# A change to a kernel

A Trainium2 kernel in raw Bass. Each change is traced through the code before it is run; then its result is given, and at the end why.

## The inputs

From the reference program:

~~~python
D_MODEL = 1024
BATCH = 1
SEQ = 512
DEPTH = 1
D_RWKV = D_MODEL
RWKV_HEAD = 64
RWKV_HEADS = D_RWKV // RWKV_HEAD
LORA_W = 64
LORA_A = 64
LORA_G = 128
DECAY_SCALE = math.exp(-0.5)
GN_EPS = 64e-5
D_CONV = D_MODEL
CONV_WIDTH = 31
N_EXPERTS = 64
TOP_K = 8
N_GROUPS = 8
TOPK_GROUPS = 4
D_EXPERT = 256
D_SHARED = 256
ROUTED_SCALE = 2.5
MOE_BLOCK = 1024
N_BRANCH = 2
LN_EPS = 1e-5
RW_SPLITS = (D_RWKV, D_RWKV, D_RWKV, LORA_W, LORA_W, LORA_A, LORA_A, LORA_G)
RW_COLS = sum(RW_SPLITS)
P_TOTAL = RW_COLS + 2 * D_CONV + N_BRANCH * D_MODEL
kernel_name = "hybrid_rwkv7_conformer_moe_encoder"
_drawn_inputs = setup_inputs
def setup_inputs(seed: int = 0) -> dict:
    key = jax.random.key(seed)
    ks = iter(jax.random.split(key, 48))
    L, D, E, F, Fs = DEPTH, D_MODEL, N_EXPERTS, D_EXPERT, D_SHARED
    beta = (8.0 * DEPTH) ** -0.25
    nrm = lambda shape, s: jax.random.normal(next(ks), shape, jnp.float32) * s
    uni = lambda shape, lo, hi: jax.random.uniform(next(ks), shape, jnp.float32, lo, hi)
    gain = lambda shape: 1.0 + nrm(shape, 0.05)
    return {
        "x": nrm((BATCH, SEQ, D), 1.0),
        "c": nrm((BATCH, D), 1.0),
        "ada_w": nrm((L, D, 6 * D), 0.5 * D ** -0.5),
        "ada_b": nrm((L, 6 * D), 0.02),
        "w_in": nrm((L, D, P_TOTAL), D ** -0.5),
        "shift_mu": uni((L, 2, RW_COLS), 0.0, 0.5),
        "w0": uni((L, 2, D_RWKV), -5.0, 1.0),
        "w_up": nrm((L, 2, LORA_W, D_RWKV), 0.1),
        "a0": nrm((L, 2, D_RWKV), 0.2),
        "a_up": nrm((L, 2, LORA_A, D_RWKV), 0.5 * LORA_A ** -0.5),
        "g_up": nrm((L, LORA_G, D_RWKV), LORA_G ** -0.5),
        "k_k": 0.85 + nrm((L, D_RWKV), 0.05),
        "k_a": gain((L, D_RWKV)),
        "r_k": nrm((L, RWKV_HEADS, RWKV_HEAD), 0.1),
        "lnx_w": gain((L, D_RWKV)),
        "lnx_b": nrm((L, D_RWKV), 0.02),
        "conv_w": nrm((L, CONV_WIDTH, D_CONV), CONV_WIDTH ** -0.5),
        "conv_b": nrm((L, D_CONV), 0.02),
        "cnorm_w": gain((L, D_CONV)),
        "cnorm_b": nrm((L, D_CONV), 0.02),
        "cpw_w": nrm((L, D_CONV, D), beta * D_CONV ** -0.5),
        "cpw_b": nrm((L, D), 0.02),
        "gate_b": nrm((L, N_BRANCH, D), 0.1),
        "w_o": nrm((L, D, D), beta * D ** -0.5),
        "ln1_w": gain((L, D)),
        "ln1_b": nrm((L, D), 0.02),
        "router_w": nrm((L, D, E), D ** -0.5),
        "router_b": nrm((L, E), 0.01),
        "exp_gate": nrm((L, E, D, F), D ** -0.5),
        "exp_up": nrm((L, E, D, F), D ** -0.5),
        "exp_down": nrm((L, E, F, D), beta * F ** -0.5),
        "sh_gate": nrm((L, D, Fs), D ** -0.5),
        "sh_up": nrm((L, D, Fs), D ** -0.5),
        "sh_down": nrm((L, Fs, D), beta * Fs ** -0.5),
        "ln2_w": gain((L, D)),
        "ln2_b": nrm((L, D), 0.02),
    }
def setup_inputs(seed=0):
    import zlib
    import numpy as np
    out = dict(_drawn_inputs(seed))
    spreads = {}
    factors = {'lnx_b': 2.804, 'conv_b': 2.867, 'cnorm_b': 3.016, 'ln2_b': 2.943, 'cnorm_w': 2.823}
    for name, (base, spread) in spreads.items():
        noise = np.random.default_rng([zlib.crc32(name.encode()), seed]).standard_normal(out[name].shape)
        drawn = base * np.exp(spread * noise) if base else spread * noise
        out[name] = __import__('jax').numpy.asarray(drawn.astype(out[name].dtype))
    for name, factor in factors.items():
        out[name] = (out[name] * factor).astype(out[name].dtype)
    return out
~~~

## The kernel

This version passes the check below. Parts that the changes do not touch are left out, as marked.

~~~python
from contextlib import ExitStack
import math
import concourse.bass as bass
from concourse import mybir
F32 = mybir.dt.float32
I32 = mybir.dt.int32
F32R = mybir.dt.float32r
ALU = mybir.AluOpType
ACT = mybir.ActivationFunctionType
AX_X = mybir.AxisListType.X
P = 128
T = 512
D = 1024
# ... lines 14 to 26 left out
    def __init__(self, eng, sem, held=None):
        self.eng, self.sem, self.n, self.trip, self.held = eng, sem, 0, 0, held
# ... lines 29 to 33 left out
    def mark(self, ins):
        ins.then_inc(self.sem, 1)
        self.n += 1
    def wait(self, but=0):
# ... lines 38 to 44 left out
class Scope:
# ... lines 46 to 51 left out
    def sb(self, name, shape, dt=F32):
        return self.ctx.enter_context(self.nc.sbuf_tensor(f"{self.stage}_{name}", list(shape), dt))
    def ps(self, name, shape=(P, 512)):
        return self.ctx.enter_context(self.nc.psum_tensor(f"{self.stage}_{name}", list(shape), F32))
    def sem(self, name):
        self.sems.append(self.nc.alloc_semaphore(f"{self.stage}_{name}"))
        return self.sems[-1]
HD = 64
C = 64
# ... lines 61 to 63 left out
def scan_masks(nc, g, ch, mlow, mup, mg):
    sum64, mean64, cmask = (g[n] for n in ("sum64", "mean64", "cmask"))
    def keep(ap, base, pattern, mult, op=ALU.is_ge):
        ch(nc.gpsimd.affine_select(out=ap, in_=ap, compare_op=op, fill=0.0, base=base, pattern=pattern,
                                   channel_multiplier=mult))
# ... lines 69 to 72 left out
    def blocks(ap, b):
# ... lines 74 to 107 left out
N_COLS, N_PAR = 6, 7
def modulation_and_norm(nc, g, x, c, ada_w, ada_b, shift_mu, conv_w, conv_b, cnorm_w, cnorm_b, cpw_b, gate_b,
                        w0, a0, k_k, k_a, r_k, lnx_w, lnx_b, w_in):
    with ExitStack() as ctx:
# ... lines 112 to 140 left out
        silu_done, mod_done, var_done, std_done, xn_done, tp_done, tp_used, dve, masks = (s.sem(n) for n in (
# ... lines 142 to 240 left out
        def _(v):
# ... lines 242 to 251 left out
            par = tp[1][:, 0:N_PAR * KC].rearrange("p (n k) -> p k n", n=N_PAR)
            ch.mark(nc.vector.tensor_scalar(g["par"][:, :, 0:4], par[:, :, 0:4], 0.5, None, ALU.mult))
            ch.mark(nc.vector.tensor_copy(g["par"][:, :, 4], par[:, :, 4]))
            ch.mark(nc.vector.tensor_scalar(g["par"][:, :, 5], par[:, :, 5], 0.5, None, ALU.mult))
            ch.mark(nc.vector.tensor_scalar(g["par"][:, :, 6], par[:, :, 5], -0.5, 1.0, ALU.mult, ALU.add))
            ch(nc.vector.tensor_copy(g["par"][:, :, 7], par[:, :, 6]))
# ... lines 258 to 312 left out
RAW, SPLIT, BANKS_P, N_ST = 5, 4, 5, 4
# ... lines 314 to 334 left out
def projections_and_conv(nc, g, ada_w, ada_b, w_in, cpw_w, w_up, a_up):
    with ExitStack() as ctx:
# ... lines 337 to 343 left out
        lo, inb0, wst0, GC, kk0, kd0, sq0, par = (g[n] for n in ("lo", "inb0", "wst0", "GC", "kk0", "kd", "sq", "par"))
        QR, KB = [g["QR0"], g["QR1"]], [g["KB0"], g["KB1"]]
# ... lines 346 to 360 left out
        eL, nrm = free8[6], free8[7]
        sq2 = g["sq"]
# ... lines 363 to 366 left out
        stored = [s.sem(f"stored{i}") for i in range(N_ST)]
# ... lines 368 to 371 left out
        S = {n: s.sem(n) for n in names}
# ... lines 373 to 436 left out
        def _(pool):
            ch = Chain(pool, S["pchain"])
            def v3(ap):
                return ap.rearrange("p (n c) -> p n c", c=C)
            def decay_and_rate(d):
# ... lines 442 to 452 left out
                if d == 0:
                    pool.wait_ge(S["kk_rn"], 1)
                    pool.wait_ge(S["kk_done"], 1)
                    ch(nc.gpsimd.tensor_tensor(kk0, kk0, nrm, ALU.mult))
                ch(nc.gpsimd.tensor_tensor(ta[d], ta[d], kk0, ALU.mult))
            def keys(d):
                pool.wait_ge(S["exps"], d + 1)
                ch.mark(nc.gpsimd.tensor_tensor(QR[d][:, 0], v3(kk0), v3(tw[d]), ALU.mult))
                ch.mark(nc.gpsimd.tensor_tensor(QR[d][:, 1], v3(inb0[:, 0]), v3(eL if d == 0 else tw[d]), ALU.mult))
                ch.mark(nc.gpsimd.tensor_tensor(KB[d][:, 1], v3(ta[d]), v3(Ls[d]), ALU.mult))
                ch(nc.gpsimd.tensor_tensor(KB[d][:, 0], v3(kd0[:, d]), v3(Ls[d]), ALU.mult))
# ... lines 464 to 467 left out
        def _(pe):
# ... lines 469 to 507 left out
            def norm_kk():
                pe.wait_ge(S["kk_sq"], 1)
                pe.wait_ge(S["part_done"], KC)
                nc.tensor.matmul(pmod[:], g["sum64"][:], sq2).then_inc(S["ss_done"], 1)
# ... lines 512 to 544 left out
        def _(act):
            def high(n):
# ... lines 547 to 549 left out
                nc.scalar.activation(w_hi[:, n % SPLIT], w[:, n % RAW], ACT.Copy).then_inc(S["w_high"], 1)
            def evict(n):
                kind, i = TILES[n]
                src, out = bank[n % BANKS_P][:], taken[n % BANKS_P]
                act.wait_ge(S["tile_done"], n + 1)
                if kind == "hb":
                    if i >= 2:
                        wait_taken(act, n - 3)
                    nc.scalar.activation(sg[:, i % 2], src, ACT.Sigmoid).then_inc(out, 1)
                elif kind == "ga":
                    nc.scalar.activation(wait_stored(act, n), src, ACT.Sigmoid, bias=cols[:, 4, i:i + 1]).then_inc(out, 1)
                elif kind == "gb":
                    nc.scalar.activation(gb[:, i], src, ACT.Sigmoid, bias=cols[:, 5, i:i + 1]).then_inc(out, 1)
                elif kind in RKV or kind == "lora":
                    tile = TILE0[kind] + i
                    nc.scalar.activation(wait_stored(act, n), src, ACT.Copy, scale=mu[:, 2, tile:tile + 1]).then_inc(S["base_done"], 1)
            def read_part(c):
# ... lines 567 to 569 left out
                nc.scalar.activation(part[:, c % 2], pmod[:], ACT.Copy).then_inc(S["part_done"], 1)
            def squares():
                for k in range(KC):
                    act.wait_ge(S["cent"], k + 1)
                    nc.scalar.activation(hsq[:, k], hc[:, k], ACT.Square).then_inc(S["sq_done"], 1)
# ... lines 575 to 582 left out
            def high_h():
                act.wait_ge(S["tile_done"], N_U)
                for k in range(KC):
                    act.wait_ge(S["silu"], k + 1)
                    nc.scalar.activation(u_hi[:, k], hc[:, k], ACT.Copy).then_inc(S["h_high"], 1)
            ch = Chain(act, S["achain"])
            def squares_kk():
                act.wait_ge(S["inb_in"], 48)
                act.wait_ge(S["mod_done"], KC)
                nc.scalar.activation(kk0, inb0[:, 1], ACT.Copy, scale=par[:, 0, 4:5]).then_inc(S["kk_done"], 1)
                nc.scalar.activation(sq2, inb0[:, 1], ACT.Square, scale=par[:, 0, 4:5]).then_inc(S["kk_sq"], 1)
# ... lines 594 to 597 left out
            def tanh_parts(d):
                act.wait_ge(S["zw"], 2 * d + 2)
                nc.scalar.activation(tw[d], pmod[:], ACT.Tanh, scale=0.5, bias=par[:, 0, d:d + 1]).then_inc(S["th"], 1)
                nc.scalar.activation(ta[d], prow[:], ACT.Tanh, scale=0.5, bias=par[:, 0, 2 + d:3 + d]).then_inc(S["th"], 1)
            def exps(d):
# ... lines 603 to 608 left out
                nc.scalar.activation(Ls[d], Ls[d], ACT.Exp, scale=-1.0).then_inc(S["exps"], 1)
# ... lines 610 to 643 left out
        def _(v):
# ... lines 645 to 651 left out
            def evict(n):
                kind, i = TILES[n]
                src, out = bank[n % BANKS_P], taken[n % BANKS_P]
                if kind == "ha":
                    v.wait_ge(S["tile_done"], n + 1)
                    wait_taken(v, n - 1)
                    nc.vector.tensor_tensor(hp[:, i, PAD:PAD + T], src[:], sg[:, i % 2], ALU.mult).then_inc(out, 1)
# ... lines 659 to 665 left out
                elif kind == "cpw":
                    v.wait_ge(S["tile_done"], n + 1)
                    nc.vector.scalar_tensor_tensor(wait_stored(v, n), src[:], cols[:, 3, i:i + 1], gb[:, i],
                                                   ALU.add, ALU.mult).then_inc(out, 1)
            def taps(count):
                for _ in range(count):
# ... lines 672 to 677 left out
                    src = hp[:, k, j:j + T]
# ... lines 679 to 739 left out
def constants(nc, g):
    with ExitStack() as ctx:
        s = Scope(nc, ctx, "const")
        ms, done = s.sem("ms"), s.sem("done")
        block = ctx.enter_context(nc.Block())
        @block.gpsimd
        def _(pool):
# ... lines 747 to 751 left out
            nc.gpsimd.memset(g["mean1024"][:], 1.0 / D).then_inc(done, 1)
# ... lines 753 to 757 left out
NCH = T // C
PAIRS = D // P
JOBS = 2 * PAIRS
# ... lines 761 to 763 left out
QUAD = NCH // 2
UNITS = 2
QS = 4
RAS = 3
BL = 16
NB = C // BL
HEADS = [slice(h * HD, (h + 1) * HD) for h in range(2)]
# ... lines 771 to 781 stand in the diff
def fills(J, at):
    for name, k in FILL[J % 2][at]:
        if name == "Z":
            n, k, end = J - 1, k, JOBS
        elif name in BY_PAIR:
            n, k, end = J // 2 + k, 0, PAIRS
        else:
            n, k, end = J + k, 0, JOBS
# ... lines 790 to 793 left out
class UnitUses:
    def __init__(self):
        self.use, self.of, self.taken = {}, {}, 0
        self.take(FIRST)
        for J in range(JOBS):
# ... lines 799 to 801 left out
            self.take(fills(J, "F"))
# ... lines 803 to 805 left out
        self.take([("MEAN", PAIRS - 1, 0), ("VAR", PAIRS - 1, 0), ("DV", PAIRS - 1, 0)])
    def take(self, keys):
        for key in keys:
            if key[0] != "Z":
                self.use[key] = (self.taken % UNITS, self.taken // UNITS)
                self.of[self.use[key]] = key
                self.taken += 1
def rwkv(nc, g, w_up, a_up, g_up):
    plan = UnitUses()
# ... lines 815 to 821 stand in the diff
        par, lnx = g["par"], g["lnx"]
        kk = [g["kk0"], s.sb("kk1", [P, T])]
        sq, sq2 = g["sq"], s.sb("sq2", [P, T])
        nrm, rn, dev, rd = (s.sb(n, [P, QUAD, 2]) for n in ("nrm", "rn", "dev", "rd"))
        tw, ta, lw, Ls, Es = (s.sb(n, [P, T]) for n in ("tw", "ta", "lw", "Ls", "Es"))
        eE, eN, eL = (s.sb(n, [P, T]) for n in ("eE", "eN", "eL"))
        kd = g["kd"]
        bb = s.sb("bb", [P, T])
        bon = [s.sb(f"bon{i}", [P, T]) for i in range(3)]
        gbuf = [s.sb(f"gbuf{i}", [P, T]) for i in range(2)]
        GC = g["GC"]
        QR = [g[f"QR{i}"] for i in range(3)] + [s.sb("QR3", [P, 2, NCH, C])]
        KB = [g[f"KB{i}"] for i in range(3)] + [s.sb("KB3", [P, 2, NCH, C])]
        RAs = [s.sb(f"RA{i}", [P, NCH, C]) for i in range(RAS)]
        RAT = s.sb("RAT", [P, NCH, C])
        RBs = [s.sb(f"RB{i}", [P, NCH, 2, C]) for i in range(QS)]
# ... lines 838 to 846 left out
        yf, fsq, yn = (s.sb(n, [P, T]) for n in ("yf", "fsq", "yn"))
        fin = [s.sb(f"fin{i}", [P, 2, T]) for i in range(2)]
        mlow, mup, mg, side, eye, sum64, mean64, cmask = (g[n] for n in MASKS)
        unit = [s.ps(f"unit{i}", (P, 2, 512)) for i in range(UNITS)]
        sbank, ybank, tbank, xbank = (s.ps(n) for n in ("sbank", "ybank", "tbank", "xbank"))
        X = xbank[:, 0:BL * BL].rearrange("p (i j) -> p i j", i=BL)
        full = [s.sem(f"full{i}") for i in range(UNITS)]
        free = [s.sem(f"free{i}") for i in range(UNITS)]
        names = """gst_ready kk_sq th logw scanned edone kk_done exps
            bd_ready masks unit_mat zeroed cleared ra_read rat_ready dumped blocks solved stored landed0 landed1 start_ready u_full u_read t_full tn_ready tt_ready t5a t5d ac_dve
# ... lines 857 to 863 stand in the diff
            return a.broadcast_to([P, n] + list(ap.shape[1:]))
        def flat(ap):
            return ap.rearrange("p a t -> p (a t)")
        def wait_full(eng, key):
            u, n = uses[key]
            eng.wait_ge(full[u], n + 1)
            return unit[u]
# ... lines 871 to 875 left out
        def rows_of(image, d, c):
            return bass.AP(image.tensor, d * IMAGE + c * NB * CORNER, [[C, HD], [PLANE, NCH], [1, C]])
        def corners_of(image, first, n):
            return bass.AP(image.tensor, first * CORNER, [[CORNER, n], [C, BL], [1, BL]])
        def per_head(ap):
            return ap.rearrange("p (h c) -> p h c", h=2)[:, :, 0]
        @block.sync
        def _(sp):
# ... lines 884 to 896 stand in the diff
            def load_gate(p):
                if p >= 1:
                    wait_read(sp, ("G", p - 1, 0))
                sp.dma_start(gst[:], g_up[0, :, p * P:(p + 1) * P]).then_inc(S["gst_ready"], 16)
            def load_fin(p):
                if p >= 2:
# ... lines 903 to 909 stand in the diff
                else:
                    sp.wait_ge(S["rat_ready"], s + 1)
                    src = RAT
                if s >= 1:
# ... lines 914 to 919 stand in the diff
                sp.dma_start(XR[HEADS[d]], corners_of(g["gram"], d * HD, HD)).then_inc(S["blocks"], 16)
            def to_images(s):
                if s == 0:
                    sp.wait_ge(S["cleared"], 64)
                else:
                    sp.wait_ge(S["landed0"], 32 * s)
                    sp.wait_ge(S["landed1"], 32 * s)
                sp.wait_ge(S["solved"], s + 1)
                sp.dma_start(corners_of(g["solved"], 0, P), XS[:]).then_inc(S["stored"], 16)
                sp.wait_ge(S["stored"], 16 * (s + 1))
                if s >= 1:
                    wait_full(sp, ("AC", 2 * (s - 1), 0))
                for c in range(2):
                    sp.dma_start(land[0][HEADS[c]], rows_of(g["solved"], 0, c)).then_inc(S["landed0"], 16)
                if s >= 1:
                    sp.wait_ge(S["u_full"], 4 * s - 1)
# ... lines 936 to 957 stand in the diff
                to_images(p + 1)
            load_fin(PAIRS - 1)
        @block.gpsimd
        def _(pool):
            ch = Chain(pool, S["pchain"])
            def v3(ap):
                return ap.rearrange("p (n c) -> p n c", c=C)
            def decay_and_rate(q):
                p, d = divmod(q, 2)
                pool.wait_ge(S["th"], q + 1)
# ... lines 968 to 981 stand in the diff
                kp, Qq, Kq = kk[p % 2], QR[q % QS], KB[q % QS]
                if d == 0:
                    wait_read(pool, ("KN", p, 0))
                ch(nc.gpsimd.tensor_tensor(bb[:], bb[:], kp[:], ALU.mult))
                if q >= QS:
                    wait_read(pool, ("PR", q - QS, 0))
# ... lines 988 to 999 stand in the diff
                pool.wait_ge(fin_ready[p % 2], 32 * (p // 2 + 1))
                nc.gpsimd.tensor_tensor(gbuf[p % 2][:], gbuf[p % 2][:], fin[p % 2][:, 0], ALU.mult).then_inc(S["gm_done"], 1)
            def level_masks():
                for d, (low, high) in enumerate(((mlow, mup), (mup, mlow))):
# ... lines 1004 to 1010 left out
                pool.sem_inc(S["masks"], 1)
            nc.gpsimd.memset(U[:], 0.0).then_inc(S["zeroed"], 1)
            for done in ("logw", "edone", "bd_ready"):
                pool.sem_inc(S[done], 2)
            pool.sem_inc(S["rkk"], 1)
            ch(nc.gpsimd.memset(I16[:], 0.0))
            nc.gpsimd.affine_select(out=I16[:], in_=I16[:], compare_op=ALU.not_equal, fill=1.0, base=0,
                                    pattern=[[1, BL], [-1, BL]], channel_multiplier=0).then_inc(S["unit_mat"], 1)
# ... lines 1019 to 1037 stand in the diff
                u, n = uses[key]
                if n > 0:
                    pe.wait_ge(free[u], n)
                    name, k, _ = plan.of[u, n - 1]
                    if name == "AC":
                        pe.wait_ge(S["ac_dve"], k + 1)
# ... lines 1044 to 1052 left out
            def low_rank(key):
                q = key[1]
                p, d = divmod(q, 2)
                pe.wait_ge(wst_ready[p % 2], 64 * (p // 2 + 1))
# ... lines 1057 to 1063 left out
            def norm_kk(key):
                pe.wait_ge(S["kk_sq"], key[1] + 1)
# ... lines 1066 to 1078 left out
            def spread(key):
                name, p, _ = key
                pe.wait_ge(S["rn_ready" if name == "KN" else "rd_ready"], p if name == "KN" else p + 1)
                o, src = begin(key), rn if name == "KN" else rd
                for b in range(QUAD):
                    for h in range(2):
                        ins = mm(o[HEADS[h], 0, b * P:(b + 1) * P], src[:, b, h:h + 1].broadcast_to([P, HD]), g["ident"][:])
                end(ins, key)
            def bonus(key):
                pe.wait_ge(S["rkk"], key[1] + 1)
                end(mm(begin(key)[:, 0], sum64[:], sq[:]), key)
# ... lines 1090 to 1092 left out
            def gram(key):
                name, q, _ = key
                of = 1 if name == "GB" else 0
                pe.wait_ge(S["bd_ready"], q + 1)
                o = begin(key)
                for i, h, c in crossed():
                    hs, n = HEADS[h], 2 * i + c
                    ins = mm(o[HEADS[c], h, i * P:(i + 1) * P], KB[q % QS][hs, of, n], QR[q % QS][hs, 0:2, n])
                end(ins, key)
            def turn(key):
# ... lines 1103 to 1113 stand in the diff
            def values(key):
                _, J, _ = key
                wait_read(pe, ("TV", J - J % 2, 0))
                wait_read(pe, ("GK", J, 0))
                o = begin(key)
                for n in range(NCH):
                    for cs in HEADS:
                        ins = mm(o[cs, 0, n * C:(n + 1) * C], MKs[J % 2][cs, n, 0], Vtm[cs, n])
                end(ins, key)
            def off_product(J, level):
                if level == 0:
                    pe.wait_ge(S["start_ready"], J + 1)
                    pe.wait_ge(S["t5a"], J)
                    pe.wait_ge(S["t5d"], J)
                else:
                    pe.wait_ge(S["tn_ready"], J + 1)
# ... lines 1130 to 1133 left out
                ins.then_inc(S["u_full"], 1)
            def step_inverse(J, level):
                pe.wait_ge(S["u_read"], 2 * J + level + 1)
# ... lines 1137 to 1139 left out
                ins.then_inc(S["t_full"], 1)
            def apply_inverse(J):
                key = ("AC", J, 0)
                pe.wait_ge(S["t5a"], J + 1)
                pe.wait_ge(S["t5d"], J + 1)
                wait_read(pe, ("TQ", J, 0))
                wait_read(pe, ("MV", J, 0))
# ... lines 1147 to 1152 left out
            def read_out(J):
                key = ("PR", J, 0)
                wait_read(pe, ("AC", J, 0))
                pe.wait_ge(S["ac_dve"], J + 1)
                wait_read(pe, ("TB", J, 0))
                wait_read(pe, ("GB", J, 0))
# ... lines 1159 to 1208 left out
            for J in range(JOBS):
# ... lines 1210 to 1223 left out
                wait_read(pe, ("TK", J, 0))
# ... lines 1225 to 1229 left out
                fill(J, "H")
                pe.wait_ge(S["ys_done"], J + 1)
                sums(J, 1).then_inc(S["s_full"], 1)
                fill(J, "I")
            for n in range(1, NCH):
                state(JOBS - 1, n)
            mean(("MEAN", PAIRS - 1, 0))
            variance(("VAR", PAIRS - 1, 0))
            spread(("DV", PAIRS - 1, 0))
        @block.scalar
        def _(act):
            ch = Chain(act, S["achain"])
# ... lines 1242 to 1250 stand in the diff
                act.wait_ge(S["edone"], q)
                o = wait_full(act, key)
                ch.mark(nc.scalar.activation(tw[:], o[:, 0], ACT.Tanh, scale=0.5, bias=par[:, p, d:d + 1]))
                now_read(nc.scalar.activation(ta[:], o[:, 1], ACT.Tanh, scale=0.5, bias=par[:, p, 2 + d:3 + d]), key)
# ... lines 1255 to 1257 left out
            def exps(q):
                act.wait_ge(S["edone"], q + 1)
                ch.mark(nc.scalar.activation(eE[:], Es[:], ACT.Exp))
                ch.mark(nc.scalar.activation(eN[:], Ls[:], ACT.Exp, scale=-1.0))
                if q % 2 == 0:
                    ch.mark(nc.scalar.activation(eL[:], Ls[:], ACT.Exp))
# ... lines 1264 to 1266 left out
            def gram_half(key):
                q = key[1]
                o = wait_full(act, key)[:].rearrange("p h (i a t) -> p h i a t", i=QUAD, a=2)
                nc.scalar.activation(RAs[q % RAS][:].rearrange("p (h i) t -> p h i t", h=2), o[:, :, :, 0], ACT.Copy).then_inc(S["ra_read"], 1)
            def last_level(J):
                act.wait_ge(S["t_full"], 2 * J + 2)
                d = J % 2
                rows, cs = slice(d * HALF_C, (d + 1) * HALF_C), slice((1 - d) * HALF_C, (2 - d) * HALF_C)
                nc.scalar.activation(Tts[d][rows, :, cs], tbank[rows].rearrange("p (n t) -> p n t", n=NCH)[:, :, cs], ACT.Copy).then_inc(S["t5a"], 1)
            def by_head(o):
                return o[:, 0].rearrange("p (i h t) -> p h i t", i=QUAD, h=2)
            def next_state(J, n):
                c = order(J % 2)[n]
                act.wait_ge(S["s_full"], 7 * J + n + 1)
                nc.scalar.activation(Sb[:, (n + 1) % 2], sbank[:, c * C:(c + 1) * C], ACT.Copy,
                                     scale=GC[:, J % 8, c:c + 1]).then_inc(S["s_ready"], 1)
            def square_centred(p):
                act.wait_ge(S["cent"], p + 1)
                nc.scalar.activation(fsq[:], yf[:], ACT.Square).then_inc(S["squared"], 1)
            def root(key):
                o = wait_full(act, key)
                src = o[:, 0, 0:2 * QUAD].rearrange("p (b h) -> p b h", h=2)
# ... lines 1289 to 1297 left out
            def read(key):
# ... lines 1299 to 1307 left out
                elif name == "MV":
                    copied(key, W[:, :, 1], wait_full(act, key)[:, 0].rearrange("p (n t) -> p n t", n=NCH), scale=-1.0)
                elif name == "TB":
                    copied(key, RBs[n % QS][:, :, 1].rearrange("p (h i) t -> p h i t", h=2), by_head(wait_full(act, key)))
                elif name in ("TV", "TK"):
                    copied(key, (Vtm if name == "TV" else Kt)[:].rearrange("p (h i) t -> p h i t", h=2), by_head(wait_full(act, key)))
                elif name == "ZW":
                    tanh_parts(key)
                elif name == "BO":
                    if n >= 3:
                        act.wait_ge(S["merged"], n - 2)
                    copied(key, bon[n % 3][:], wait_full(act, key)[:, 0])
# ... lines 1320 to 1327 left out
            read(("GB", 0, 0))
            read(("GB", 1, 0))
            squares(1)
            read(("SS", 1, 0))
            read(("ZW", 2, 0))
            read(("BO", 0, 0))
            exps(2)
            read(("ZW", 3, 0))
            for J in range(JOBS):
                p, d = divmod(J, 2)
                fill(J, "A")
                fill(J, "B")
                if d == 1 and p >= 1:
                    square_centred(p - 1)
                if J + 3 < JOBS:
                    exps(J + 3)
# ... lines 1344 to 1355 stand in the diff
                fill(J, "I")
            for n in range(1, NCH - 1):
                next_state(JOBS - 1, n)
            square_centred(PAIRS - 1)
            root(("VAR", PAIRS - 1, 0))
        @block.vector
        def _(v):
            ch = Chain(v, S["vchain"])
            v.sem_inc(S["scanned"], 2)
            def norm_inverse(p):
                wait_read(v, ("SS", p, 0))
                ch(nc.vector.tensor_scalar(nrm[:], nrm[:], 1e-12, None, ALU.max))
                nc.vector.reciprocal(rn[:], nrm[:]).then_inc(S["rn_ready"], 1)
            def inverse_deviation(p):
                wait_read(v, ("VAR", p, 0))
                nc.vector.reciprocal(rd[:], dev[:]).then_inc(S["rd_ready"], 1)
            def normed_keys(p):
                o = wait_full(v, ("KN", p, 0))
                v.wait_ge(S["kk_done"], p + 1)
                now_read(nc.vector.tensor_tensor(kk[p % 2][:], kk[p % 2][:], o[:, 0], ALU.mult), ("KN", p, 0))
# ... lines 1376 to 1380 left out
            def gram_read(key):
                name, q, _ = key
                d = q % 2
                if name == "GB":
                    v.wait_ge(S["ra_read"], q + 1)
                    o = wait_full(v, key)[:].rearrange("p h (i a t) -> p h i a t", i=QUAD, a=2)
                    ins = nc.vector.tensor_tensor(RBs[q % QS][:, :, 0].rearrange("p (h i) t -> p h i t", h=2), o[:, :, :, 1],
                                                  rep(rep(mg[:, d, 1], QUAD), 2), ALU.mult)
                else:
                    o = wait_full(v, key)
                    ins = nc.vector.tensor_tensor(MKs[d][:].rearrange("p u a t -> p u (a t)"),
                                                  o[:].rearrange("p b (i t) -> p (b i) t", i=QUAD), rep(flat(mg[:, d]), NCH), ALU.mult)
                now_read(ins, key)
            def turn_gram(q):
                nc.vector.transpose(RAT[:].rearrange("p n t -> p (n t)"), RAs[q % RAS][:].rearrange("p n t -> p (n t)")).then_inc(S["rat_ready"], 1)
            def turned(dst, src):
                return nc.vector.transpose(dst[:].rearrange("p n t -> p (n t)"), src[:].rearrange("p n t -> p (n t)"))
            def start(J):
                v.wait_ge(S[f"landed{J % 2}"], 32 * (J // 2 + 1))
                if J % 2 == 0:
                    if J > 0:
                        v.wait_ge(S["u_full"], 2 * J)
# ... lines 1403 to 1407 left out
            def solve_first(s):
                v.wait_ge(S["blocks"], 32 * (s + 1))
                ch(nc.vector.tensor_copy(X, I16[:]))
            def solve(ks):
                for k in ks:
# ... lines 1413 to 1416 left out
                    if k == 1:
                        nc.vector.tensor_copy(XS[:], X).then_inc(S["solved"], 1)
# ... lines 1419 to 1426 left out
            def merge(p, part):
# ... lines 1428 to 1431 left out
                elif part == 1:
                    v.wait_ge(S["bon_done"], p + 1)
# ... lines 1434 to 1437 left out
                else:
                    v.wait_ge(fin_ready[p % 2], 32 * (p // 2 + 1))
                    nc.vector.tensor_tensor(g["u1T"][:, p], yn[:], fin[p % 2][:, 1], ALU.add).then_inc(S["merged"], 1)
            def below(J, level):
                v.wait_ge(S["u_full"], 2 * J + level + 1)
                nc.vector.tensor_tensor(U[:], tbank[:].rearrange("p (n t) -> p n t", n=NCH),
                                        rep(mj[J % 2][:, level].rearrange("p b t -> p (b t)"), NCH), ALU.mult).then_inc(S["u_read"], 1)
            def raise_level(J):
                Tt = Tts[J % 2]
                v.wait_ge(S["t_full"], 2 * J + 1)
                nc.vector.tensor_tensor(Tt[:], Tt[:], tbank[:].rearrange("p (n t) -> p n t", n=NCH), ALU.add).then_inc(S["tt_ready"], 1)
                v.wait_ge(S["tt_ready"], J + 1)
                turned(Tn, Tt).then_inc(S["tn_ready"], 1)
            def last_level(J):
                v.wait_ge(S["t_full"], 2 * J + 2)
                d = J % 2
                rows, cs = slice(HD + d * HALF_C, HD + (d + 1) * HALF_C), slice((1 - d) * HALF_C, (2 - d) * HALF_C)
                nc.vector.tensor_copy(Tts[d][rows, :, cs], tbank[rows].rearrange("p (n t) -> p n t", n=NCH)[:, :, cs]).then_inc(S["t5d"], 1)
# ... lines 1456 to 1460 left out
            v.wait_ge(S["unit_mat"], 1)
            solve_first(0)
            solve(range(15, 9, -1))
            normed_keys(1)
# ... lines 1465 to 1467 left out
            v.wait_ge(S["masks"], 1)
            for J in range(JOBS):
                p, d = divmod(J, 2)
                merging = d == 0 and p >= 2
                solving = d == 1 and p + 1 < PAIRS
                if solving:
                    solve_first(p + 1)
                    solve(range(15, 9, -1))
                below(J, 0)
                if J + 3 < JOBS:
# ... lines 1478 to 1491 stand in the diff
                    solve((9, 8))
                below(J, 1)
                if merging:
                    merge(p - 2, 2)
# ... lines 1496 to 1502 left out
                if d == 0 and J + 3 < JOBS:
                    gram_read(("GB", J + 3, 0))
                    turn_gram(J + 3)
                if d == 1 and p >= 1:
# ... lines 1507 to 1514 stand in the diff
                nc.vector.tensor_tensor(RP[:, :, 0].rearrange("p (i b) t -> p b i t", b=2),
# ... lines 1516 to 1521 stand in the diff
                    merge(p - 1, 0)
                if d == 1 and J + 1 < JOBS:
                    start(J + 1)
            for part in range(1, 4):
                merge(PAIRS - 2, part)
            output(PAIRS - 1)
            centre(("MEAN", PAIRS - 1, 0))
            inverse_deviation(PAIRS - 1)
            for part in range(4):
                merge(PAIRS - 1, part)
E = 64
# ... lines 1533 to 1550 left out
def mix_and_route(nc, g, x, w_o, ln1_w, ln1_b, router_w, router_b, sh_gate, sh_up, sh_down):
    with ExitStack() as ctx:
# ... lines 1553 to 1574 left out
        A = s.sb("A", [P, TT, E])
# ... lines 1576 to 1578 left out
        before = s.sb("before", [P, P])
# ... lines 1580 to 1591 left out
        (u2_normed, scaled, x_in, rows_in, sh_in, mixed, mix_read, var1, std1, u2_ready, tp_done, tp_read, u2_out, cols_set,
         rt_in, h_done, gate_read, up_read, shd_in, sh_silu, logit, score, sel_done, dve, consts, a_ready,
         pos_done, pos_read, cnt_done, nb_ready, ci_done, m_ready, eb_done, x1_out, pc, acc_sem, row1) = (s.sem(n) for n in (
# ... lines 1595 to 1597 left out
        wo_in = [s.sem(f"wo_in{k}") for k in range(KC)]
# ... lines 1599 to 1650 left out
        def _(pe):
# ... lines 1652 to 1690 left out
            for t in range(TT):
# ... lines 1692 to 1694 left out
                nc.tensor.matmul(o, before[:], A[:, t], start=(t == 0), stop=True).then_inc(pos_done, 1)
# ... lines 1696 to 1807 left out
def moe(nc, g, exp_gate, exp_up, exp_down, ln2_w, ln2_b):
    with ExitStack() as ctx:
# ... lines 1810 to 1816 left out
        S_ = s.sb("S", [P, TT, P], BF16)
# ... lines 1818 to 1828 left out
        g_in, u_in, d_in, gathered, scattered, y_free = ([s.sem(f"{n}{p}") for p in range(SLOTS)] for n in (
            "g_in", "u_in", "d_in", "gathered", "scattered", "y_free"))
        (s_built, i_done, i_ready, x_zero, x_turned, x_high, x_split, w_high, w_split, h_done, silu_done, hm_done,
         h_turned, h_read, d_done, y0_read, y1_read, dch, held, rows_in) = (s.sem(n) for n in (
# ... lines 1833 to 1839 left out
        def blocks(eng, first, body, last):
# ... lines 1841 to 2100 left out
        (normed, scaled, last_ready, var_done, std_done, ready, out_ready, stored, dve, summed, paired) = (s.sem(n) for n in (
            "normed scaled last_ready var_done std_done ready out_ready stored dve summed paired").split())
# ... lines 2103 to 2187 left out
        def sb(name, shape, dt=F32):
            return ctx.enter_context(nc.sbuf_tensor(name, shape, dt))
# ... lines 2190 to 2255 left out
~~~

## The check

Each version is built for the chip and then run in the instruction-level simulator with its race detector on. The run must end, and the outputs must be finite and agree with the reference within bounds. A version can fail by a data race, a semaphore race, a deadlock, NaN or inf, wrong values, a read of memory that it has not written, or a refusal by the build. The simulator fills memory that was never written with NaN and refuses most reads of bytes that still belong to an earlier tile. The race detector takes semaphore waits and drains, with what follows from them, as order. Queue order serves between TensorE's matmuls and transposes, except in the row-tile case below; on another engine it does not order a compute instruction's write after an earlier compute instruction's read, whatever the distance. It also counts as data races, when nothing orders them, two engines on one PSUM bank and 32-partition quadrant, reads included; two matmuls from different row tiles of one tiling mode into one bank and quadrant; and two Pool instructions in which different Q7 cores both read or both write the same 16 partitions, the cores being counted from each operand's start partition. A wait on an engine's compute instruction covers its earlier compute instructions. Most reads of SBUF or PSUM bytes last written under another tensor's name are refused, padding included.

## Change 1, to the kernel above

~~~diff
--- before.py
+++ after.py
@@ -771,11 +771,11 @@
 CORNER = BL * C + BL
 PLANE = 2 * NB * CORNER
 IMAGE = NCH * PLANE
-FILL = {0: {"A": (("TQ", 0),), "B": (("Z", 1), ("TV", 0), ("GB", 2), ("Z", 2)), "C": (("Z", 3), ("MV", 0)), "D": (("Z", 4), ("TB", 0)),
-            "E": (("Z", 5), ("TK", 0), ("GB", 3)), "F": (("Z", 6), ("GK", 1), ("Z", 7)), "G": (("G", 0),), "H": (("ZW", 4),),
-            "I": (("SS", 2),)},
-        1: {"A": (("TQ", 0),), "B": (("Z", 1), ("MEAN", -1), ("KN", 2), ("Z", 2)), "C": (("Z", 3), ("MV", 0)), "D": (("Z", 4), ("TB", 0)),
-            "E": (("Z", 5), ("TK", 0), ("VAR", -1)), "F": (("Z", 6), ("GK", 1), ("Z", 7)), "G": (("BO", 1),), "H": (("ZW", 4),),
+FILL = {0: {"A": (("TQ", 0),), "B": (("Z", 1), ("TV", 0), ("Z", 2)), "C": (("Z", 3), ("MV", 0), ("GB", 2)), "D": (("Z", 4), ("TB", 0)),
+            "E": (("Z", 5), ("TK", 0), ("GB", 3)), "F": (("Z", 6), ("ZW", 4), ("Z", 7)), "G": (("SS", 2), ("GK", 1)), "H": (("G", 0),),
+            "I": ()},
+        1: {"A": (("TQ", 0),), "B": (("Z", 1), ("MEAN", -1), ("Z", 2)), "C": (("Z", 3), ("MV", 0), ("KN", 2)), "D": (("Z", 4), ("TB", 0)),
+            "E": (("Z", 5), ("TK", 0), ("VAR", -1)), "F": (("Z", 6), ("ZW", 4), ("Z", 7)), "G": (("GK", 1),), "H": (("BO", 1),),
             "I": (("DV", -1),)}}
 BY_PAIR = ("MEAN", "VAR", "DV", "SS", "KN", "BO", "G")
 FIRST = (("GB", 0, 0), ("GB", 1, 0), ("GK", 0, 0), ("SS", 1, 0), ("ZW", 2, 0), ("KN", 1, 0), ("BO", 0, 0), ("ZW", 3, 0))
@@ -815,7 +815,7 @@
     uses = plan.use
     with ExitStack() as ctx:
         s = Scope(nc, ctx, "rwkv")
-        inb = [g["inb0"], s.sb("inb1", [P, 3, T])]
+        inb = [g["inb0"]] + [s.sb(f"inb{i}", [P, 3, T]) for i in range(1, 3)]
         lo = g["lo"]
         wst = [g["wst0"], s.sb("wst1", [P, 2, P])]
         gst = s.sb("gst", [P, P])
@@ -857,7 +857,8 @@
             s_full s_ready ys_done y_full y_read rkk bon_done gm_done cent squared rn_ready rd_ready merged
             vchain pchain achain""".split()
         S = {n: s.sem(n) for n in names}
-        in_ready, wst_ready, fin_ready = ([s.sem(f"{n}{i}") for i in range(2)] for n in ("in_ready", "wst_ready", "fin_ready"))
+        in_ready = [s.sem(f"in_ready{i}") for i in range(3)]
+        wst_ready, fin_ready = ([s.sem(f"{n}{i}") for i in range(2)] for n in ("wst_ready", "fin_ready"))
         block = ctx.enter_context(nc.Block())
         def rep(ap, n):
             a = ap.unsqueeze(1)
@@ -884,13 +885,14 @@
             sp.sem_inc(in_ready[0], 48)
             sp.sem_inc(wst_ready[0], 64)
             def load_inputs(p):
+                if p >= 3:
+                    wait_full(sp, ("TV", 2 * (p - 3), 0))
+                    sp.wait_ge(S["bon_done"], p - 2)
+                    sp.wait_ge(S["bd_ready"], 2 * (p - 2))
                 if p >= 2:
-                    wait_full(sp, ("TV", 2 * (p - 2), 0))
-                    sp.wait_ge(S["bon_done"], p - 1)
-                    sp.wait_ge(S["bd_ready"], 2 * (p - 1))
                     sp.wait_ge(S["th"], 2 * (p - 1))
                 for j in range(3):
-                    sp.dma_start(inb[p % 2][:, j], g["rkv"][j, p]).then_inc(in_ready[p % 2], 16)
+                    sp.dma_start(inb[p % 3][:, j], g["rkv"][j, p]).then_inc(in_ready[p % 3], 16)
                 for d in range(2):
                     for w, up in enumerate((w_up, a_up)):
                         sp.dma_start(wst[p % 2][HEADS[d if w == 0 else 1 - d], w], up[0, d, :, p * P:(p + 1) * P]).then_inc(wst_ready[p % 2], 16)
@@ -903,7 +905,7 @@
                     sp.wait_ge(S["merged"], p - 1)
                 sp.dma_start(fin[p % 2][:, 0], g["gate"][0, p]).then_inc(fin_ready[p % 2], 16)
                 sp.dma_start(fin[p % 2][:, 1], g["yb"][p]).then_inc(fin_ready[p % 2], 16)
-            def to_blocks(s, d):
+            def from_gram(s, d):
                 if d == 0:
                     sp.wait_ge(S["ra_read"], 2 * s + 1)
                     src = RAs[(2 * s) % RAS]
@@ -914,6 +916,7 @@
                     sp.wait_ge(S["blocks"], 32 * s)
                 for c in range(2):
                     sp.dma_start(rows_of(g["gram"], d, c), src[HEADS[c]]).then_inc(S["dumped"], 16)
+            def blocks_of(s, d):
                 sp.wait_ge(S["dumped"], 64 * s + 32 * (d + 1))
                 if s >= 1:
                     sp.wait_ge(S["solved"], s)
@@ -936,22 +939,25 @@
                     sp.wait_ge(S["start_ready"], 2 * s)
                 for c in range(2):
                     sp.dma_start(land[1][HEADS[c]], rows_of(g["solved"], 1, c)).then_inc(S["landed1"], 16)
+            from_gram(0, 0)
+            load_inputs(1)
+            from_gram(0, 1)
+            blocks_of(0, 0)
+            blocks_of(0, 1)
             sp.wait_ge(S["zeroed"], 1)
             for d in range(2):
                 for c in range(2):
                     sp.dma_start(rows_of(g["solved"], d, c), U[HEADS[c]]).then_inc(S["cleared"], 16)
-            load_inputs(1)
-            to_blocks(0, 0)
-            to_blocks(0, 1)
             load_gate(0)
             load_fin(0)
             load_fin(1)
             to_images(0)
             for p in range(PAIRS - 1):
-                to_blocks(p + 1, 0)
                 if p + 2 < PAIRS:
                     load_inputs(p + 2)
-                to_blocks(p + 1, 1)
+                for d in range(2):
+                    from_gram(p + 1, d)
+                    blocks_of(p + 1, d)
                 if p >= 2:
                     load_fin(p)
                 load_gate(p + 1)
@@ -968,14 +974,14 @@
                 nc.gpsimd.tensor_scalar(lw[:], tw[:], -DS / 2, -DS / 2, ALU.mult, ALU.add).then_inc(S["logw"], 1)
                 ch.mark(nc.gpsimd.tensor_scalar(kd[:, d], ta[:], par[:, p, 5:6], par[:, p, 6:7], ALU.mult, ALU.add))
                 ch(nc.gpsimd.tensor_scalar(bb[:], ta[:], 0.5, 0.5, ALU.mult, ALU.add))
-                ch(nc.gpsimd.tensor_tensor(kd[:, d], kd[:, d], inb[p % 2][:, 1], ALU.mult))
+                ch(nc.gpsimd.tensor_tensor(kd[:, d], kd[:, d], inb[p % 3][:, 1], ALU.mult))
                 pool.wait_ge(S["scanned"], q + 1)
                 pool.wait_ge(S["logw"], q + 1)
                 nc.gpsimd.tensor_tensor(Es[:], Ls[:], lw[:], ALU.subtract).then_inc(S["edone"], 1)
             def bonus_terms(p):
                 if p >= 1:
                     wait_read(pool, ("BO", p - 1, 0))
-                ch(nc.gpsimd.tensor_tensor(sq[:], inb[p % 2][:, 0], kd[:, 0], ALU.mult))
+                ch(nc.gpsimd.tensor_tensor(sq[:], inb[p % 3][:, 0], kd[:, 0], ALU.mult))
                 nc.gpsimd.tensor_scalar(sq[:], sq[:], par[:, p, 7:8], None, ALU.mult).then_inc(S["rkk"], 1)
             def keys(q):
                 p, d = divmod(q, 2)
@@ -988,12 +994,12 @@
                 pool.wait_ge(S["exps"], q + 1)
                 ch.mark(nc.gpsimd.tensor_tensor(Qq[:, 0], v3(kp[:]), v3(eE[:]), ALU.mult))
                 ch.mark(nc.gpsimd.tensor_tensor(Kq[:, 1], v3(bb[:]), v3(eN[:]), ALU.mult))
-                ch.mark(nc.gpsimd.tensor_tensor(Qq[:, 1], v3(inb[p % 2][:, 0]), v3((eL if d == 0 else eE)[:]), ALU.mult))
+                ch.mark(nc.gpsimd.tensor_tensor(Qq[:, 1], v3(inb[p % 3][:, 0]), v3((eL if d == 0 else eE)[:]), ALU.mult))
                 ch(nc.gpsimd.tensor_tensor(Kq[:, 0], v3(kd[:, d]), v3(eN[:]), ALU.mult))
                 pool.sem_inc(S["bd_ready"], 1)
             def bonus(p):
                 wait_read(pool, ("BO", p, 0))
-                ch(nc.gpsimd.tensor_tensor(bon[p % 3][:], bon[p % 3][:], inb[p % 2][:, 2], ALU.mult))
+                ch(nc.gpsimd.tensor_tensor(bon[p % 3][:], bon[p % 3][:], inb[p % 3][:, 2], ALU.mult))
                 nc.gpsimd.tensor_scalar(bon[p % 3][:], bon[p % 3][:], lnx[:, 1, p:p + 1], None, ALU.add).then_inc(S["bon_done"], 1)
             def gates(p):
                 wait_read(pool, ("G", p, 0))
@@ -1019,19 +1025,18 @@
             decay_and_rate(2)
             level_masks()
             keys(2)
-            bonus(0)
             for J in range(JOBS):
                 p, d = divmod(J, 2)
                 if J + 3 < JOBS:
                     decay_and_rate(J + 3)
+                if J + 3 < JOBS:
+                    keys(J + 3)
                 if d == 1:
                     gates(p)
-                if J + 3 < JOBS:
-                    keys(J + 3)
-                if d == 0 and p + 1 < PAIRS:
-                    bonus_terms(p + 1)
-                if d == 1 and p + 1 < PAIRS:
-                    bonus(p + 1)
+                else:
+                    if p + 1 < PAIRS:
+                        bonus_terms(p + 1)
+                    bonus(p)
         @block.tensor
         def _(pe):
             def begin(key):
@@ -1103,11 +1108,11 @@
                 name, J, _ = key
                 p = J // 2
                 if name == "TV":
-                    pe.wait_ge(in_ready[p % 2], 48 * (p // 2 + 1))
+                    pe.wait_ge(in_ready[p % 3], 48 * (p // 3 + 1))
                 o = begin(key)
                 for i in range(QUAD):
                     ns = slice(2 * i, 2 * i + 2)
-                    src = {"TV": inb[p % 2][:, 2, i * P:(i + 1) * P], "TQ": flat(QR[J % QS][:, 0, ns]), "TK": flat(KB[J % QS][:, 0, ns]),
+                    src = {"TV": inb[p % 3][:, 2, i * P:(i + 1) * P], "TQ": flat(QR[J % QS][:, 0, ns]), "TK": flat(KB[J % QS][:, 0, ns]),
                            "TB": flat(KB[J % QS][:, 1, ns])}[name]
                     ins = nc.tensor.transpose(o[:, 0, i * P:(i + 1) * P], src, g["ident"][:])
                 end(ins, key)
@@ -1242,9 +1247,10 @@
             def copied(key, dst, src, scale=1.0):
                 now_read(nc.scalar.activation(dst, src, ACT.Copy, scale=scale), key)
             def squares(p):
-                act.wait_ge(in_ready[p % 2], 48 * (p // 2 + 1))
-                nc.scalar.activation(kk[p % 2][:], inb[p % 2][:, 1], ACT.Copy, scale=par[:, p, 4:5]).then_inc(S["kk_done"], 1)
-                nc.scalar.activation(sq2[:], inb[p % 2][:, 1], ACT.Square, scale=par[:, p, 4:5]).then_inc(S["kk_sq"], 1)
+                act.wait_ge(in_ready[p % 3], 48 * (p // 3 + 1))
+                act.wait_ge(S["bd_ready"], 2 * (p - 1))
+                nc.scalar.activation(kk[p % 2][:], inb[p % 3][:, 1], ACT.Copy, scale=par[:, p, 4:5]).then_inc(S["kk_done"], 1)
+                nc.scalar.activation(sq2[:], inb[p % 3][:, 1], ACT.Square, scale=par[:, p, 4:5]).then_inc(S["kk_sq"], 1)
             def tanh_parts(key):
                 q = key[1]
                 p, d = divmod(q, 2)
@@ -1344,12 +1350,12 @@
                 fill(J, "C")
                 fill(J, "D")
                 last_level(J)
+                if d == 0 and p + 2 < PAIRS:
+                    squares(p + 2)
                 fill(J, "E")
                 o = wait_full(act, ("AC", J, 0))
                 copied(("AC", J, 0), AC[:, QUAD:NCH].rearrange("p u a t -> p (u a t)"), o[:, 1])
                 fill(J, "F")
-                if d == 0 and p + 2 < PAIRS:
-                    squares(p + 2)
                 fill(J, "G")
                 fill(J, "H")
                 next_state(J, 0)
@@ -1478,14 +1484,14 @@
                     scan(J + 3)
                 if d == 0:
                     start(J + 1)
-                    if J + 2 < JOBS:
-                        gram_read(("GB", J + 2, 0))
                 else:
                     if p >= 1:
                         centre(("MEAN", p - 1, 0))
-                    if p + 2 < PAIRS:
-                        normed_keys(p + 2)
                 raise_level(J)
+                if d == 0 and J + 2 < JOBS:
+                    gram_read(("GB", J + 2, 0))
+                if d == 1 and p + 2 < PAIRS:
+                    normed_keys(p + 2)
                 if merging:
                     merge(p - 2, 1)
                 if solving:
@@ -1507,8 +1513,6 @@
                     inverse_deviation(p - 1)
                 o = wait_full(v, ("AC", J, 0))
                 nc.vector.tensor_copy(AC[:, 0:QUAD].rearrange("p u a t -> p (u a t)"), o[:, 0]).then_inc(S["ac_dve"], 1)
-                if J + 1 < JOBS:
-                    gram_read(("GK", J + 1, 0))
                 if d == 0 and p >= 1:
                     output(p - 1)
                 o = wait_full(v, ("PR", J, 0))[:].rearrange("p b (i a t) -> p b i a t", i=QUAD, a=2)
@@ -1516,6 +1520,8 @@
                                         QR[J % QS][:, 1].rearrange("p (i b) t -> p b i t", b=2), o[:, :, :, 0], ALU.subtract)
                 now_read(nc.vector.tensor_tensor(RP[:, :, 1].rearrange("p (i b) t -> p b i t", b=2),
                                                  rep(rep(eye[:], QUAD), 2), o[:, :, :, 1], ALU.subtract), ("PR", J, 0))
+                if J + 1 < JOBS:
+                    gram_read(("GK", J + 1, 0))
                 if d == 0 and p + 2 < PAIRS:
                     norm_inverse(p + 2)
                 if d == 1 and p >= 1:
~~~

### Trace

1. Hunks in order.
 - FILL: GB(J+2) and KN(p+2) move from B to C, ZW(J+4) from H to F, SS from I to G, GK from F to G, G and BO to H. This changes the order of PSUM `unit` uses.
 - `inb` grows to three buffers (+6 KiB per partition), with `in_ready` of three semaphores.
 - `load_inputs`: slot `p % 3`, waits reindexed.
 - `to_blocks` splits into `from_gram` (dumps, semaphore `dumped`) and `blocks_of` (waits on `dumped`, reads back into XR, semaphore `blocks`).
 - SP prologue and loop reordered.
 - Pool: `inb[p % 3]`, `bonus` moved, `keys` before `gates`.
 - PE `turn` and ACT `squares`: `p % 3`; `squares` gains a `bd_ready` wait and moves ahead of fill E.
 - DVE: the GB, KN and GK reads move.

2. Unit ring, even J. PE order as printed: TQ, TV, MV, GB(J+2), TB, TK, GB(J+3), AC, ZW(J+4), then PR, SS, GK(J+1), G. PR's place after F is inferred, because lines 803 to 805 are left out. ACT reads TQ, TV, MV, GB half, TB, TK, GB half, AC, ZW, SS, G. DVE reads GB(J+2), GB(J+3), AC, PR, GK. Both are subsequences of the same order, so the two-slot ring shows no crossing. GB(J+2) needs `bd_ready` J+3, from `keys(J+2)` in trip J-1. At J=0 that is the prologue's `keys(2)`.

3. Odd J: KN(p+2) in C needs `rn_ready` p+2, given by `norm_inverse(p+2)` at the end of trip J-1. DVE reads it after `raise_level(J)`. The placement of `step_inverse` among the fills is in lines left out; nothing printed makes a cycle.

4. Does `load_inputs` free a slot in time? For argument 3 it overwrites slot 0, which held pair 0. Waits: TV(0) full, `bon_done` >= 1 (`bonus(0)`), `bd_ready` >= 2 (the keys of pair 0), `th` >= 4 for `wst[1]`, which pair 1 used. `bonus_terms(0)` is in the earlier stage. For argument 7, slot 1 held pair 4: TV(8), `bon_done` >= 5, `bd_ready` >= 10. The Pool read by `bonus_terms(4)` precedes `bonus(4)` on Pool, and a wait on a compute instruction covers the engine's earlier compute instructions. Argument 2 takes fresh `inb2`, and `th` >= 2 guards `wst[0]`. The readers not named, ACT's `squares` and Pool's `decay_and_rate`, run before the keys that `bd_ready` counts.

5. `in_ready` counts: slot 0 gets 48 by `sem_inc`, 96 from load 3, 144 from load 6. `48 * (p // 3 + 1)` gives 48, 96, 144. Can load 4 raise `in_ready[1]` while a wait for 48 is open? TV(2) full and `bd_ready` >= 4 come first, and those follow PE's wait and ACT's `squares(1)`. Settled.

6. `squares(p+2)` writes `kk[p % 2]` at J=2p. Last readers are Pool's keys(2p) and keys(2p+1), covered by `act.wait_ge(S["bd_ready"], 2 * (p - 1))`, which at argument p+2 is 2p+2. Count: two up front, and keys(q) makes q+1, so 2p+2 means keys(2p+1). Those run in trip J-2, hence no stall. `sq2` was last read by SS(p+1), whose unit ACT itself has already waited for.

7. Pool: `bonus_terms(p+1)` reads `kd[:, 0]` of q=2p+2, written in trip J-1; trip J's decay writes `kd[:, 1]`. `bonus(p)` waits for BO(p), read in the prologue for 0 and in H of trip 2p-1 otherwise. Inputs for decay(2p+4): its `th` follows ACT's `squares(p+2)` and so its input wait. The new order holds.

8. SP prologue, the split pair. Each `from_gram(s, d)` issues two DMAs: `sp.dma_start(rows_of(g["gram"], d, c), src[HEADS[c]]).then_inc(S["dumped"], 16)`. `blocks_of(s, d)` waits `sp.wait_ge(S["dumped"], 64 * s + 32 * (d + 1))`.
 Old order: dump d=0 (32 possible), wait 32, read; dump d=1 (64 possible), wait 64, read. Each wait equalled the total then issued.
 New order: `from_gram(0, 0)`, `load_inputs(1)`, `from_gram(0, 1)`, `blocks_of(0, 0)`, `blocks_of(0, 1)`. At `blocks_of(0, 0)` the wait is for 32, while four DMAs worth 64 have been issued on the same semaphore.

9. Does anything order the first two dumps before the last two? Between them, `load_inputs(1)` has no wait at p=1 (both conditions are false). `from_gram(0, 1)` waits `rat_ready` >= 1, which DVE raises after transposing `RAs[1]`; that follows gram reading, not a dump landing. The `blocks` wait is under `s >= 1`. So nothing waits on `dumped` before the second pair goes out.
 The Trainium skill's DMA page says completion is not FIFO per issuing engine, and that DMAs sharing one semaphore can fill each other's count before the first has landed. Thus 32 can be reached with increments from the d=1 dumps while the d=0 image is still being written. `corners_of(g["gram"], 0, HD)` then reads DRAM that this wait does not guard.

10. Do the images share bytes, making it harmless? IMAGE is 8 planes of 8 corners, 64 corners, so d=0 covers corners 0 to 63 and d=1 the next 64. The read needs exactly the d=0 dumps, so the wait cannot be satisfied correctly by the others.

11. The main loop: `from_gram(p+1, 0)`, `blocks_of(p+1, 0)`, then d=1. Waits of 64s+32 and 64s+64 meet totals of the same size. Clean there; only trip s=0 is exposed.

12. SP progress: `load_inputs(p+2)` now leads each trip, and needs bonus(p-1) (trip 2p-2) and ZW(2p+1) (trip 2p-3). `to_images(p)` before it needs `u_full` 4p-1, trip 2p-1. `squares(p+2)` needs it in trip 2p. No cycle shows. The whole space total cannot be formed; 6 KiB is modest.

13. Weighing: no deadlock, legality fault or wrong index shows in the printed lines. The certain defect is in the prologue, on every schedule: a wait for 32 on `dumped` with 64 in flight from unordered DMAs. The unguarded read of `gram` follows from that same wait, so the forecast is a semaphore race, with a data race report as the nearest alternative.

Verdict before the run: it fails with a semaphore race (chance of passing: 7 in 100).

### Result

The version failed with a semaphore race.

~~~text
SemaphoreRace: SP (I-4040) waits for semaphore $119 rwkv_dumped >= 32, which can be met by SP (I-4027) (incremented it to 16), SP (I-4028) (incremented it to 32) and also by SP (I-4037) (incremented it to 48), SP (I-4038) (incremented it to 64): on hardware the wait may pass after either.
~~~

## Trying a fix

Steps 8 and 9 found it. I-4027 and I-4028 are the d=0 dumps, I-4037 and I-4038 the d=1 dumps, and I-4040 is the wait of `blocks_of(0, 0)` for 32. One `dumped` semaphore per direction makes that wait count only its own image and keeps both dumps in flight.

~~~diff
--- before.py
+++ after.py
@@ -854,5 +854,5 @@
         free = [s.sem(f"free{i}") for i in range(UNITS)]
         names = """gst_ready kk_sq th logw scanned edone kk_done exps
-            bd_ready masks unit_mat zeroed cleared ra_read rat_ready dumped blocks solved stored landed0 landed1 start_ready u_full u_read t_full tn_ready tt_ready t5a t5d ac_dve
+            bd_ready masks unit_mat zeroed cleared ra_read rat_ready dumped0 dumped1 blocks solved stored landed0 landed1 start_ready u_full u_read t_full tn_ready tt_ready t5a t5d ac_dve
             s_full s_ready ys_done y_full y_read rkk bon_done gm_done cent squared rn_ready rd_ready merged
             vchain pchain achain""".split()
@@ -916,7 +916,7 @@
                     sp.wait_ge(S["blocks"], 32 * s)
                 for c in range(2):
-                    sp.dma_start(rows_of(g["gram"], d, c), src[HEADS[c]]).then_inc(S["dumped"], 16)
+                    sp.dma_start(rows_of(g["gram"], d, c), src[HEADS[c]]).then_inc(S[f"dumped{d}"], 16)
             def blocks_of(s, d):
-                sp.wait_ge(S["dumped"], 64 * s + 32 * (d + 1))
+                sp.wait_ge(S[f"dumped{d}"], 32 * (s + 1))
                 if s >= 1:
                     sp.wait_ge(S["solved"], s)
~~~

Each `blocks_of(s, d)` now waits for `32 * (s + 1)`, exactly what `from_gram` has issued for that direction, and the next stage's dumps follow that wait on SP. The patch costs one semaphore and no buffer space. A left-out line that still names `dumped` would break the build, which is unlikely, since every printed user is mended. A second fault in the reordered unit uses, hidden by the first stop, is the larger risk. Chance of passing: 82 in 100.

The patched version passed the check.

The run confirms that waiting per direction removes the race and that nothing else in the reordered kernel fails the check; the patched version was not run on a chip. The patch cures the fault: the d=1 dumps can no longer fill the first wait. It costs one more semaphore and gives up no part of the change. Waiting for 64 before `blocks_of(0, 0)` would also do, but would hold the d=0 read for the d=1 dumps.

## Why change 1 failed

The rule is in the message and in the Trainium skill's DMA page: DMAs in flight on one semaphore can fill each other's count, and completion is not FIFO per issuer. Before the change, `to_blocks(0, 0)` waited for its own dumps before `to_blocks(0, 1)` issued more. After the change all four dumps are issued before the first wait for 32, so a chip could read stale `gram` bytes into `XR`; how often that would happen was not measured.

The trace in hindsight. The forecast was right. Steps 8 and 9 decided it. Step 10's count of 64 corners per direction holds, and step 11 rightly confines the fault to s=0. Step 2 rested on left-out lines for where AC and PR take their units; step 3 left the place of `step_inverse` open. The patched version, which keeps the new fill order, three `inb` slots and moved `squares`, passed, so those doubts are closed for the check. No second fault was named.

To carry over. When a helper that issues DMAs and then waits is split so that several issues precede the first wait, compare each wait's value with the total already issued on that semaphore, the prologue included. A smaller value does not tell which DMAs have landed, unless the increments it leaves out are ordered after those it counts.
